# Two-layer conditioned transformer block with gated delta-rule, convolution, attention and feed-forward

A Trainium2 kernel in Tile, and a series of changes to it. Each change is traced through the code, then its result is given.

The Python classes record every instruction through `Program.record`, which gathers dependencies and tile users. `Program.order` then simulates the five engines, picks ready instructions by priority and gives each tagged tile a slot of its tag; `emit` writes the resulting sequence, and each slot is a separate one-buffer tag. The feed-forward products go through `mm3`, which takes each operand as a high and a low float32r part and adds three products in a PSUM bank. The even layer combines a gated delta rule with a conformer branch (`glu`, `conv31`, `conformer`), the odd layer holds attention, and `ffn` runs gated feed-forward sublayers while `fill` generators compute modulation vectors. Most working data lives in 46 `p4` pages of 128 by 1024 floats, reused when a tile's last user has been issued.

## The inputs

The reference program's inputs, by name, type and shape:

~~~text
x: float32 [1, 512, 1024]
c: float32 [1, 1024]
ctx: float32 [1, 256, 1024]
c_ctx: float32 [1024]
ada_w: float32 [2, 1024, 9216]
ada_b: float32 [2, 9216]
ln_g: float32 [2, 3, 1024]
ln_b: float32 [2, 3, 1024]
ffn_w_gu: float32 [2, 2, 1024, 5632]
ffn_w_down: float32 [2, 2, 2816, 1024]
even_w_in: float32 [1, 1024, 3088]
even_qkv_conv: float32 [1, 5, 1536]
gdn_a_log: float32 [1, 2, 4]
gdn_dt_bias: float32 [1, 2, 4]
gdn_out_norm: float32 [1, 128]
cf_dw_conv: float32 [1, 31, 512]
cf_dw_bias: float32 [1, 512]
cf_ln_g: float32 [1, 512]
cf_ln_b: float32 [1, 512]
even_w_out: float32 [1, 1024, 1024]
attn_w_in: float32 [1, 1024, 1536]
attn_q_norm: float32 [1, 128]
attn_k_norm: float32 [1, 128]
attn_w_out: float32 [1, 1024, 1024]
~~~

## The kernel

This version passes the check below. Parts that the changes do not touch are left out, as marked.

~~~python
import contextlib
import heapq
import math
import numpy as np
import concourse.bass as bass
import concourse.bacc as bacc
import concourse.tile as tile
from concourse import mybir
F32 = mybir.dt.float32
F32R = mybir.dt.float32r
I32 = mybir.dt.int32
AF = mybir.ActivationFunctionType
ALU = mybir.AluOpType
PSUM = bass.MemoryType.PSUM
DRAM = bass.MemoryType.DRAM
class Tile:
    def __init__(self, name, shape, dt, pool, tag):
        self.name, self.shape, self.dt, self.pool, self.tag = name, list(shape), dt, pool, tag
        self.first = self.last = self.made = self.slot = None
        self.left = 0
        self.seen = []
class View:
    __slots__ = ("tile", "ap", "how")
    def __init__(self, tile, ap, how=()):
        self.tile, self.ap, self.how = tile, ap, how
    @property
    def shape(self):
        return self.ap.shape
    @property
    def dtype(self):
        return self.ap.dtype
    def __getitem__(self, i):
        return View(self.tile, self.ap[i], self.how + (("__getitem__", (i,), {}),))
    def _do(self, f, *a, **k):
        return View(self.tile, getattr(self.ap, f)(*a, **k), self.how + ((f, a, k),))
    def rearrange(self, *a, **k):
        return self._do("rearrange", *a, **k)
    def bitcast(self, *a):
        return self._do("bitcast", *a)
    def to_broadcast(self, *a):
        return self._do("to_broadcast", *a)
    def real(self):
# ... lines 43 to 69 left out
class Op:
    __slots__ = ("n", "eng", "f", "a", "k", "deps", "outs", "wait", "est", "pri", "cost", "tiles", "start", "end", "at", "set", "lab", "bytes")
class Engine:
    def __init__(self, prog, name):
        self.prog, self.name = prog, name
    def __getattr__(self, f):
        return lambda *a, **k: self.prog.record(self.name, f, a, k)
SILU, EXP = 1, 2
SETS = {AF.Silu: SILU, AF.Exp: EXP, AF.Tanh: SILU | EXP}
def cols(v):
    return math.prod(v.shape[1:])
class Program:
    LAT = 0.2
    SAME = {"tensor": 0.0, "vector": 0.127, "scalar": 0.15, "gpsimd": 0.107, "sync": 0.2}
    WINDOW = 3.413
    def __init__(self, slots):
        self.dry = bacc.Bacc("TRN2", target_bir_lowering=False, num_devices=1)
        self.slots = slots
        self.ops, self.tiles, self.bias, self.labels = [], [], 0, []
        for e in ("tensor", "vector", "scalar", "gpsimd", "sync"):
            setattr(self, e, Engine(self, e))
    def tile(self, shape, dt, name, pool, tag=None):
# ... lines 92 to 94 left out
        return View(t, self.dry.dram_tensor(name, list(shape), dt).ap())
    @contextlib.contextmanager
    def rank(self, n):
        old, self.bias = self.bias, self.bias + n
        yield
        self.bias = old
    def record(self, eng, f, a, k):
        o = Op()
        o.n, o.eng, o.f, o.a, o.k = len(self.ops), eng, f, a, k
# ... lines 104 to 126 left out
        for t in o.tiles:
            t.left += 1
        o.deps = sorted(deps)
        o.pri = o.n + self.bias
        o.cost, o.set = self.price(o), 0
        if eng == "scalar":
            o.set = SETS.get(a[2], 0)
        self.ops.append(o)
        return o
    def price(self, o):
        a, f = o.a, o.f
        o.bytes = 0
        if f == "matmul":
            n = cols(a[2])
            if a[0].shape[0] == 32 and a[1].shape[0] == 128 and "skip_group_check" in o.k:
                return 0.02 + n * 0.0006
            if a[1].dtype == F32R:
                return 0.0025 + n * 0.000417 if n >= 256 else n * 0.00167
            return 0.01 + n * 0.00168
        if f == "transpose":
            return max(0.03, a[1].shape[0] * 0.00084)
        if f == "dma_start":
            o.bytes = math.prod(a[0].shape) * 4
            return 0.45
        n = cols(a[0])
        if f == "tensor_reduce":
            n = cols(a[1])
        psum = any(isinstance(v, View) and v.tile.pool == "psum" for v in a)
        if o.eng == "vector":
            two = sum(isinstance(v, View) for v in a) > 2
            if f in ("tensor_scalar", "memset", "tensor_copy") and not psum and not two:
                return 0.1 + n * 0.00054
            return 0.06 + n * 0.00105 + 0.063 * (f == "scalar_tensor_tensor")
        if o.eng == "scalar":
            return 0.13 + n * 0.00068 if psum else 0.15 + n * 0.00077 + 0.12 * isinstance(o.k.get("scale"), View)
        if f == "memset":
            return 0.03 + n * 0.0009
        return 0.36 + n * 0.0007 if f == "tensor_scalar" else 0.1 + n * 0.0021
    def order(self, look=30.0, reserve=1, ahead=30.0, patience=0.2, margin=600):
        ops = self.ops
        N = len(ops)
        users = [[] for _ in range(N)]
        for o in ops:
            o.wait, o.est, o.start = len(o.deps), 0.0, None
            for d in o.deps:
                users[d].append(o.n)
        for o in reversed(ops):
            for d in o.deps:
                ops[d].pri = min(ops[d].pri, o.pri)
        occ, free = {}, {}
        for tag, n in self.slots.items():
            occ[tag] = np.zeros(N + 1, np.int32)
            free[tag] = [(0.0, i) for i in range(n)]
        for t in self.tiles:
            if t.tag and t.first is not None:
                occ[t.tag][t.first:t.last + 1] += 1
        for tag, v in occ.items():
            if v.max() > self.slots[tag]:
                raise ValueError(f"{tag}: {v.max()} tiles live at instruction {v.argmax()} ({ops[v.argmax()].lab})")
        lines = []
        for key in (lambda o: (o.pri, o.n), lambda o: o.n):
            pos, x, mms = [0.0] * N, 0.0, []
            for o in sorted(ops, key=key):
                pos[o.n] = x
                x += o.cost if o.eng == "tensor" else 0.1 * o.cost
                if o.eng == "tensor":
                    mms.append(o.n)
            lines.append([pos, mms, 0])
# ... lines 195 to 198 left out
        idle = dict.fromkeys(engines, 0.0)
        wire, table, frontier, done = 0.0, 0, 0, 0
        held = []
        for o in ops:
            if not o.wait:
                heapq.heappush(soon[o.eng], (0.0, o.n))
        now = 0.0
        seq = []
        warm, busy, edge = False, 0.0, self.WINDOW
        def fits(o):
            far = look if o.deps and o.eng != "sync" else ahead
            if all(h < len(m) and p[o.n] > p[m[h]] + far for p, m, h in lines):
                return False
            for t in o.tiles:
                if t.tag and t.slot is None:
                    if not free[t.tag] or free[t.tag][0][0] > now:
                        return False
                    if t.first != frontier and frontier < t.first:
                        m = occ[t.tag][frontier:t.first].max()
                        if m + (reserve if o.eng == "sync" and t.tag in ("p4",) else 0) >= self.slots[t.tag]:
                            return False
            return True
        while done < N:
            moved = False
            for e in engines:
                if idle[e] > now:
                    continue
                s, r = soon[e], ready[e]
                while s and s[0][0] <= now:
                    n = heapq.heappop(s)[1]
                    heapq.heappush(r, (ops[n].pri, n))
                pick, aside, other = None, [], None
                tries = 0
                while r and tries < 60:
                    c = heapq.heappop(r)
                    o = ops[c[1]]
                    tries += 1
                    if not fits(o):
                        aside.append(c)
                        continue
                    if e == "scalar" and o.set and table and not o.set & table:
                        if other is None:
                            other = c
                            continue
                        aside.append(c)
                        continue
                    pick = c
                    break
                if other is not None:
                    if pick is None or pick[0] > other[0] + 250:
                        if pick is not None:
                            aside.append(pick)
                        pick = other
                    else:
                        aside.append(other)
                for c in aside:
                    heapq.heappush(r, c)
                if pick is None:
                    continue
                o = ops[pick[1]]
                if s and s[0][0] <= now + patience and ops[s[0][1]].pri + margin < pick[0] and fits(ops[s[0][1]]):
                    heapq.heappush(r, pick)
                    continue
                moved = True
                cost = o.cost
                if e == "scalar" and o.set:
                    if table and not o.set & table:
                        cost += 1.28
                        table = o.set
                    else:
                        table = o.set & table if table else o.set
                for t in o.tiles:
                    if t.tag and t.slot is None:
                        t.slot = heapq.heappop(free[t.tag])[1]
                        if frontier < t.first:
                            occ[t.tag][frontier:t.first] += 1
                if e == "tensor":
                    while now >= edge:
                        warm = busy > 0.75 * self.WINDOW or warm and busy > 0.33 * self.WINDOW
                        busy, edge = 0.0, edge + self.WINDOW
                    if not warm:
                        cost *= 2
                    busy += cost
                o.start = now
                o.at = len(seq)
                seq.append(o)
                idle[e] = now + cost
                o.end = now + cost
                if o.bytes:
                    wire = max(wire, now + 1.3) + o.bytes / 360e3 + 0.03
                    o.end = wire + 0.9
                done += 1
                for t in o.tiles:
                    t.left -= 1
                    end_of[t] = max(end_of.get(t, 0.0), o.end)
                    if t.left == 0 and t.tag:
                        heapq.heappush(free[t.tag], (end_of[t] + self.LAT, t.slot))
                        occ[t.tag][frontier:t.last + 1] -= 1
                for u in users[o.n]:
                    q = ops[u]
                    q.wait -= 1
                    q.est = max(q.est, o.end + (self.SAME[o.eng] if q.eng == o.eng else self.LAT + 0.08 * (q.eng == "tensor")))
                    if not q.wait:
                        heapq.heappush(soon[q.eng], (q.est, u))
                if e == "tensor":
# ... lines 304 to 317 left out
    def emit(self, tc, pools, seq):
# ... lines 319 to 321 left out
        with tc.manual_schedule():
            for o in seq:
                for t in o.tiles:
                    if t.made is None:
                        k = {"tag": f"{t.tag}{t.slot}", "bufs": 1} if t.tag else {}
                        t.made = pools[t.pool].tile(t.shape, t.dt, name=t.name, **k)
# ... lines 328 to 330 left out
CTX, LAT = 256, 512
NT = CTX + LAT
FF = 2816
NF = FF // 128
ALPHA = 4.0 ** 0.25
MAGIC = 1597463007.0
BIG = 1e30
C_ = (0, CTX, 1)
L_ = (CTX, LAT, 0)
L1 = (CTX, 256, 0)
L2 = (CTX + 256, 256, 0)
R_ADA = 100
class Feat:
    def __init__(self, net, K, dt=F32, ctx=True):
        page = lambda s: net.page(dt).rearrange("p (s n) -> p s n", s=s)
        self.C = [page(4) for _ in range(K // 4)] if ctx else None
        self.L = [page(2) for _ in range(K // 2)]
        self.K = K
    def groups(self, c0, n):
        if c0 < CTX:
            return [(4 * i, t[:, :, c0:c0 + n]) for i, t in enumerate(self.C)]
        return [(2 * i, t[:, :, c0 - CTX:c0 - CTX + n]) for i, t in enumerate(self.L)]
    def at(self, k, c0, n):
        t, s = (self.C, 4) if c0 < CTX else (self.L, 2)
        c0 -= 0 if c0 < CTX else CTX
        return t[k // s][:, k % s, c0:c0 + n]
    def pages(self):
        return (self.C or []) + self.L
class Net:
    SLOTS = {"b": 8, "p4": 46, "cA": 3, "cB": 3, "gate": 3, "nwt": 3, "lnS": 6, "gt": 5, "inv": 2, "ms": 8, "kv": 2, "qv": 4, "st": 4, "mx": 8}
    def __init__(self, io, out):
        self.nc, self.io, self.out = Program(self.SLOTS), io, out
    def bank(self):
        return self.nc.tile([128, 512], F32, "b", "psum", "b")
    def page(self, dt=F32):
        return self.nc.tile([128, 1024], dt, "p4", "work", "p4")
    def small(self, shape, tag):
        return self.nc.tile(shape, F32, tag, "work", tag)
    def const(self, shape, name, dt=F32):
        return self.nc.tile(shape, dt, name, "const")
    def dram(self, shape, name):
        return self.nc.tile(shape, F32, name, "dram")
    def mm3(self, ps, a, b, start, stop):
        mm = self.nc.tensor.matmul
        mm(ps, a[0], b[0], start=start, stop=False)
        mm(ps, a[0], b[1], start=False, stop=False)
        mm(ps, a[1], b[0], start=False, stop=stop)
    def halves(self, src, hi, lo):
        self.nc.scalar.activation(hi, src, AF.Copy)
        self.nc.vector.tensor_tensor(lo, src, hi.bitcast(F32), op=ALU.subtract)
# ... lines 381 to 420 left out
    def new_x(self):
        self.xh, self.xl = Feat(self, 8, F32R), Feat(self, 8, F32R)
    def x_pair(self, k, c0, n):
        return self.xh.at(k, c0, n), self.xl.at(k, c0, n)
# ... lines 425 to 448 left out
    def ada(self, l, blk):
# ... lines 450 to 462 left out
        P = 32 * nt
# ... lines 464 to 477 left out
    def ada_sum(self, l, i, conds=2):
# ... lines 479 to 481 left out
        for k in range(8):
            raw = self.page()
            nc.sync.dma_start(raw, w[k, :, 1024 * i:1024 * i + 1024])
            for m in range(conds):
                c = self.cond[:, k, m:m + 1]
                if k == 0:
                    acc.append(self.page())
                    nc.vector.tensor_scalar(acc[m], raw, c, None, op0=ALU.mult)
                else:
                    nc.vector.scalar_tensor_tensor(acc[m], raw, c, acc[m], op0=ALU.mult, op1=ALU.add)
            yield
        ps = self.bank()
        for e in range(2):
            for m in range(conds):
                q = conds * e + m
                nc.tensor.matmul(ps[32 * q:32 * q + 32, :], self.ones32, acc[m][:, 512 * e:512 * e + 512], start=True, stop=True, skip_group_check=True)
        P = 64 * conds
        sb = self.page()
        nc.scalar.activation(sb[0:P, 0:512], ps[0:P, :], AF.Copy)
        pt = self.bank()
        for j in range(4):
            nc.tensor.transpose(pt[:, 128 * j:128 * j + P], sb[0:P, 128 * j:128 * j + 128], self.ident[0:P, 0:P])
        for e in range(2):
            for m in range(conds):
                q = conds * e + m
                o = 8 * i + 4 * e
                nc.vector.tensor_tensor(self.mods[l][:, m, o:o + 4], pt.rearrange("p (j x) -> p x j", x=128)[:, 32 * q, :], self.adab[:, l, o:o + 4], op=ALU.add)
        yield
    def ada_sums(self, l, *mods):
        for i in mods:
            yield from self.ada_sum(l, i, self.conds(l, i))
    def conds(self, l, i):
        return 1 if l == 1 and i > 4 else 2
    def chunk(self, l, i):
        return self.mods[l][:, :, 8 * i:8 * i + 8]
    def coef(self, l, i, gb=None):
        nc = self.nc
        n = self.conds(l, i)
        t, s = (self.chunk(l, j)[:, 0:n] for j in (i, i + 1))
        A = self.small([128, 2, 8], "cA")[:, 0:n]
        nc.vector.tensor_scalar(A, s, 1.0, None, op0=ALU.add)
        if gb is None:
            return A, t
        B = self.small([128, 2, 8], "cB")[:, 0:n]
        g, b = (v[:, None, :].to_broadcast([128, n, 8]) for v in gb)
        nc.vector.tensor_tensor(B, A, b, op=ALU.mult)
        nc.vector.tensor_tensor(B, B, t, op=ALU.add)
        nc.vector.tensor_tensor(A, A, g, op=ALU.mult)
        return A, B
    def half_gate(self, l, i):
        n = self.conds(l, i)
        g = self.small([128, 2, 8], "gate")[:, 0:n]
        self.nc.vector.tensor_scalar(g, self.chunk(l, i)[:, 0:n], 0.5, None, op0=ALU.mult)
        return g
    def ln_cols(self, l, i):
        o = (l * 3 + i) * 8
        return (self.lngb[:, o:o + 8], self.lngb[:, 48 + o:48 + o + 8],
                self.lnag[:, o:o + 8], self.lnag[:, 48 + o:48 + o + 8])
    def rsqrt(self, y, v):
        nc = self.nc
        p, n = v.shape[0], v.shape[1]
        u = self.small([128, 128], "nwt")[0:p, 0:n]
        nc.vector.tensor_scalar(y.bitcast(I32), v.bitcast(I32), -0.5, MAGIC, op0=ALU.mult, op1=ALU.add)
        nc.vector.tensor_scalar(v, v, -0.5, None, op0=ALU.mult)
        for _ in range(3):
# ... lines 547 to 555 left out
    def normalize(self, groups, n, eps):
        nc = self.nc
        T = n // 128
        nk = sum(g.shape[1] for g in groups)
        inv = 1.0 / (128 * nk)
        def colsum(ps, src, k, R):
            for s in range(src.shape[1]):
                for c in range(T):
                    q = (k + s) % R * T + c
                    nc.tensor.matmul(ps[32 * q:32 * q + 32, 0:128], self.ones32, src[:, s, 128 * c:128 * c + 128],
                                     start=k + s < R, stop=k + s >= nk - R, skip_group_check=True)
            return k + src.shape[1]
        ps = self.bank()
        k = 0
        for g in groups:
            k = colsum(ps, g, k, 4 // T)
        S = self.small([128, 128], "lnS")
        nc.vector.tensor_scalar(S, ps[:, 0:128], inv, None, op0=ALU.mult)
        pm = self.spread(S, T)
        ps = self.bank()
        k = 0
        for g in groups:
            s = g.shape[1]
            nc.vector.tensor_tensor(g, g, pm[:, None, 0:n].to_broadcast([128, s, n]), op=ALU.subtract)
            sq = self.page()[:, 0:s * n].rearrange("p (s n) -> p s n", n=n)
            nc.scalar.activation(sq, g, AF.Square)
            k = colsum(ps, sq, k, 1)
        P = 32 * T
        V = self.small([128, 128], "lnS")
        R = self.small([128, 128], "lnS")
        nc.vector.tensor_scalar(V[0:P], ps[0:P, 0:128], inv, eps, op0=ALU.mult, op1=ALU.add)
        self.rsqrt(R[0:P], V[0:P])
        pr = self.spread(R[0:P], T)
        for g in groups:
            nc.vector.tensor_tensor(g, g, pr[:, None, 0:n].to_broadcast([128, g.shape[1], n]), op=ALU.mult)
    def normalize_x(self, c0, n):
        self.normalize([g for _, g in self.xa.groups(c0, n)], n, 1e-5)
    def modulate(self, c0, n, cond, A, B, ag, ab):
        nc = self.nc
        for (k, z), (_, h), (_, l) in zip(*(x.groups(c0, n) for x in (self.xa, self.xh, self.xl))):
# ... lines 596 to 604 left out
            else:
                for s in range(ns):
                    nc.gpsimd.tensor_scalar(z[:, s], z[:, s], ag[:, k + s:k + s + 1], ab[:, k + s:k + s + 1], op0=ALU.mult, op1=ALU.add)
    def residual(self, ps, m, c0, n, gate, cond):
        x = self.xa.at(m, c0, n)
        self.nc.vector.scalar_tensor_tensor(x, ps[:, 0:n], gate[:, cond, m:m + 1], x, op0=ALU.mult, op1=ALU.add)
    def ffn(self, l, i, head, body, tail, gate, then, fill, first=None):
        nc = self.nc
        wgu = self.io["ffn_w_gu"][l, i].rearrange("(k p) n -> p k n", p=128)
        wd = self.io["ffn_w_down"][l, i].rearrange("(k p) n -> k p n", p=128)
        ctx = body[0][0] < CTX
        hid = {}
        def U(j):
            if j % 2 == 0:
                hid[j // 2] = Feat(self, 4, F32R, ctx)
            return [self.weight(wgu[:, :, o + 128 * j:o + 128 * j + 128]) for o in (0, FF)]
        def Dn(g):
            return [self.weight(wd[j][:, None, :], 1024) for j in (2 * g, 2 * g + 1)]
        def up(j, chs, w):
            h = hid[j // 2]
            for c0, n, cond in chs:
                pg, pu = self.bank(), self.bank()
                for (hi, lo), ps in zip(w, (pg, pu)):
                    for k in range(8):
                        self.mm3(ps[:, 0:n], (hi[:, k, :], lo[:, k, :]), self.x_pair(k, c0, n), k == 0, k == 7)
                sg = self.page()[:, 0:n]
                nc.scalar.activation(sg, pg[:, 0:n], AF.Silu)
                nc.vector.tensor_tensor(sg, sg, pu[:, 0:n], op=ALU.mult)
                self.halves(sg, h.at(2 * (j % 2), c0, n), h.at(2 * (j % 2) + 1, c0, n))
        def down(g, chs, w):
            h = hid[g]
            for c0, n, cond in chs:
                for m in range(8):
                    ps = self.bank()
                    for e in range(2):
                        self.mm3(ps[:, 0:n], tuple(x[:, 0, 128 * m:128 * m + 128] for x in w[e]),
                                 (h.at(2 * e, c0, n), h.at(2 * e + 1, c0, n)), e == 0, e == 1)
                    self.residual(ps, m, c0, n, gate, cond)
        def extra(n):
            with nc.rank(R_ADA):
                for _ in range(n):
                    next(fill, None)
        G = NF // 2
        w0, w1 = U(0), U(1)
        for ch in head:
            up(0, [ch], w0)
            up(1, [ch], w1)
        if first:
            first()
        gate = self.half_gate(l, gate)
        for g in range(1, G):
            up(2 * g, body, U(2 * g))
            extra(2)
            down(g - 1, body, Dn(g - 1))
            extra(2)
            if g < G - 1:
                up(2 * g + 1, body, U(2 * g + 1))
                extra(2)
        for _ in fill:
            pass
        w = U(NF - 1)
        if then is None:
            d = self.last_weights(l, i, gate[:, 0, :])
            for ch in tail:
                up(NF - 1, [ch], w)
                for t in range((ch[0] - CTX) // 128, (ch[0] - CTX + ch[1]) // 128):
                    self.finish(d, hid[G - 1], t)
            return
        d = None
        for ch in tail:
            up(NF - 1, [ch], w)
            d = d or Dn(G - 1)
            for c in ([ch] if ch[1] == 256 else [(ch[0], 256, ch[2]), (ch[0] + 256, 256, ch[2])]):
                down(G - 1, [c], d)
                then(c)
R_CONV, N_CONF, N_TAPS = 2500, 4, 6
class Six:
    def __init__(self, net):
        self.pages = [net.page() for _ in range(3)]
    def __getitem__(self, t):
        return self.pages[t // 2][:, 512 * (t % 2):512 * (t % 2) + 512]
    def head(self, i, h):
        return self.pages[i].rearrange("p (t c) -> p t c", t=2)[:, :, 128 * h:128 * h + 128]
class Even:
    def even_params(self):
        nc, io = self.nc, self.io
        self.qw = self.const([128, 60], "qw")
        self.rows_to_cols(self.qw, [io["even_qkv_conv"][0].rearrange("j (i p) -> (j i) p", p=128)])
        self.dw = self.const([128, 124], "dw")
        self.rows_to_cols(self.dw, [io["cf_dw_conv"][0].rearrange("j (i p) -> (j i) p", p=128)])
        nc.vector.tensor_scalar(self.dw, self.dw, 0.5, None, op0=ALU.mult)
        self.cf = self.const([128, 13], "cf")
        self.rows_to_cols(self.cf, [io["cf_dw_bias"][0].rearrange("(i p) -> i p", p=128),
                                    io["cf_ln_g"][0].rearrange("(i p) -> i p", p=128),
                                    io["cf_ln_b"][0].rearrange("(i p) -> i p", p=128),
                                    io["gdn_out_norm"]])
        ab = self.const([128, 2, 8], "ab")
        nc.sync.dma_start(ab[:, 0, :], io["gdn_a_log"][0].rearrange("d h -> (d h)")[None, :].to_broadcast([128, 8]))
        nc.sync.dma_start(ab[:, 1, :], io["gdn_dt_bias"][0].rearrange("d h -> (d h)")[None, :].to_broadcast([128, 8]))
        nc.scalar.activation(ab[:, 0, :], ab[:, 0, :], AF.Exp)
        self.expa, self.dtb = ab[:, 0, :], ab[:, 1, :]
# ... lines 706 to 708 left out
        for d in range(2):
            s = 1 if d == 0 else -1
            for t, v, fill in ((self.cum[d], 1.0, 0.0), (self.incl[d], 0.0, -BIG)):
                nc.gpsimd.memset(t, v)
                nc.gpsimd.affine_select(t, t, pattern=[[s, 128]], compare_op=ALU.is_ge, fill=fill, base=0, channel_multiplier=-s)
            nc.gpsimd.memset(self.strict[d], 0.0)
            nc.gpsimd.affine_select(self.strict[d], self.strict[d], pattern=[[-s, 128]], compare_op=ALU.is_gt, fill=BIG, base=0, channel_multiplier=s)
        self.ones = self.const([128, 128], "ones")
        nc.vector.memset(self.ones, 1.0)
# ... lines 718 to 744 left out
    def gates(self):
# ... lines 746 to 754 left out
        T = lambda name: self.const([128, 6, 8], name)
# ... lines 756 to 797 left out
    def qkv(self, kind, h, dst):
# ... lines 799 to 810 left out
        for i, o in enumerate((0, 260, 516)):
            nc.scalar.activation(dst.head(i, h), acc[:, o:o + 256].rearrange("p (t n) -> p t n", n=128), AF.Silu)
    def inv_norm(self, src, dst):
        nc = self.nc
        ss = self.page()
        for t in range(0, 6, 2):
            sq = self.page()
            nc.scalar.activation(sq, src.pages[t // 2], AF.Square)
            v = sq.rearrange("p (t h n) -> p t h n", t=2, h=4)
            ps = self.bank()
            for h in range(4):
                nc.tensor.matmul(ps[32 * h:32 * h + 32, 0:256], self.ones32, v[:, :, h, :], start=True, stop=True, skip_group_check=True)
            nc.scalar.activation(ss[:, 128 * t:128 * t + 256], ps[:, 0:256], AF.Copy)
        v = self.small([128, 24], "inv")
        for o, n in ((0, 4), (4, 2)):
            ps = self.bank()
            for t in range(n):
                nc.tensor.transpose(ps[:, 128 * t:128 * t + 128], ss[:, 128 * (o + t):128 * (o + t) + 128], self.ident)
            nc.vector.tensor_scalar(v[:, 4 * o:4 * (o + n)].rearrange("p (t h) -> p t h", h=4),
                                    ps[:, 0:128 * n].rearrange("p (t h r) -> p t h r", t=n, r=32)[:, :, :, 0],
                                    1e-6, None, op0=ALU.add)
        self.rsqrt(dst, v)
    def glu(self, i):
        nc = self.nc
        bC, bL = self.proj(2576 + 128 * i)
        th = self.page()
        nc.scalar.activation(th[:, 0:256], bC[:, 0:256], AF.Tanh, scale=0.5)
        nc.scalar.activation(th[:, 256:768], bL, AF.Tanh, scale=0.5)
        bC, bL = self.proj(2064 + 128 * i)
        x = self.page()
        for o, n in ((0, 15), (271, 15), (798, 15)):
            nc.gpsimd.memset(x[:, o:o + n], 0.0)
        nc.vector.scalar_tensor_tensor(x[:, 15:271], th[:, 0:256], 1.0, bC[:, 0:256], op0=ALU.add, op1=ALU.mult)
        nc.vector.scalar_tensor_tensor(x[:, 286:798], th[:, 256:768], 1.0, bL, op0=ALU.add, op1=ALU.mult)
        self.gin.append(x)
    def conv31(self, i):
        nc = self.nc
        x = self.gin[i]
        a, p = self.page()[:, 0:783], self.page()[:, 0:783]
        tap = lambda j: (x[:, j:j + 783], self.dw[:, 4 * j + i:4 * j + i + 1])
        D = 31 - N_TAPS
        v, w = tap(0)
        nc.vector.tensor_scalar(a, v, w, None, op0=ALU.mult)
        v, w = tap(D)
        nc.scalar.activation(p, v, AF.Copy, scale=w)
        for j in range(D + 1, 31):
            v, w = tap(j)
            t = self.page()[:, 0:783]
            nc.scalar.activation(t, v, AF.Copy, scale=w)
            nc.gpsimd.tensor_tensor(p, p, t, op=ALU.add)
        for j in range(1, D):
            v, w = tap(j)
            nc.vector.scalar_tensor_tensor(a, v, w, a, op0=ALU.mult, op1=ALU.add)
        b = self.cf[:, i:i + 1]
        nc.vector.scalar_tensor_tensor(a, p, b, a, op0=ALU.add, op1=ALU.add)
        self.gin[i] = a
    def conformer(self):
        nc = self.nc
        self.ch, self.cl = Feat(self, 4, F32R), Feat(self, 4, F32R)
        for c0, n, _ in (C_, L_):
            o = c0 if c0 < CTX else c0 + 15
            X = [x[:, o:o + n] for x in self.gin]
            self.normalize([x[:, None, :] for x in X], n, 1e-5)
            for i, x in enumerate(X):
                nc.scalar.activation(x, x, AF.Silu, scale=self.cf[:, 4 + i:5 + i], bias=self.cf[:, 8 + i:9 + i])
                self.halves(x, self.ch.at(i, c0, n), self.cl.at(i, c0, n))
    def zgate(self, h):
        nc = self.nc
        bC, bL = self.proj(1536 + 128 * h)
        v = self.page()[:, 0:NT]
        nc.scalar.activation(v[:, 0:CTX], bC[:, 0:CTX], AF.Silu)
        nc.scalar.activation(v[:, CTX:NT], bL, AF.Silu)
        nc.gpsimd.tensor_scalar(v, v, self.cf[:, 12:13], 0.0, op0=ALU.mult, op1=ALU.add)
        nc.sync.dma_start(self.z[h], v)
    def token_major(self, src, dst, scale=None):
        nc = self.nc
        for t in range(6):
            ps = self.bank()
            for h in range(4):
                nc.tensor.transpose(self.hs(ps, h), self.hs(src[t], h), self.ident)
            if scale is None:
                nc.scalar.activation(dst[t], ps, AF.Copy)
            else:
                nc.vector.tensor_tensor(self.by_head(dst[t]), self.by_head(ps), self.over(scale[:, t, :]), op=ALU.mult)
    def feature_major(self, src, dst):
        nc = self.nc
        for t in range(6):
            ps = self.bank()
            for h in range(4):
                nc.tensor.transpose(self.hs(ps, h), self.hs(src[t], h), self.ident)
            nc.scalar.activation(dst[t], ps, AF.Copy)
    def hs(self, ap, h):
        return ap[:, 128 * h:128 * h + 128]
    def by_head(self, ap):
        return ap.rearrange("p (h n) -> p h n", h=4)
    def over(self, v):
        return v[:, :, None].to_broadcast([128, 4, 128])
    def each(self, m):
        return m[:, None, :].to_broadcast([128, 4, 128])
    def row(self, t, d):
        p = self.page()
# ... lines 912 to 914 left out
    def make_m(self, t, d, M):
        nc = self.nc
        p = self.row(t, d)
        E = p[:, 512:1024]
# ... lines 919 to 928 left out
    def solve16(self, M, d, n, res):
        nc = self.nc
        m = 4 * n
        P = 8 * m
# ... lines 933 to 940 left out
        A = pg[0:P, 0:256].rearrange("p (r c) -> p r c", c=16)
# ... lines 942 to 944 left out
        X = pg[0:P, 256:512].rearrange("p (r c) -> p r c", c=16)
        U = pg[0:P, 512:768].rearrange("p (r c) -> p r c", c=16)
        T = pg[0:P, 768:1024].rearrange("p (r c) -> p r c", c=16)
# ... lines 948 to 967 left out
    def spread16(self, v, dst):
        self.nc.gpsimd.tensor_tensor(dst.rearrange("p (h b c) -> p h b c", h=4, c=16),
                                     v[:, :, None, :].to_broadcast([128, 4, 8, 16]),
                                     self.same.rearrange("p (b c) -> p b c", c=16)[:, None, :, :].to_broadcast([128, 4, 8, 16]), op=ALU.mult)
# ... lines 972 to 985 left out
    def level(self, G, s):
        nc = self.nc
        U, X, Y, C = G["U"], G["X"], G["Y"], G["C"][s]
# ... lines 989 to 1000 left out
    def last_level(self, G):
        nc = self.nc
        t, d = G["id"]
        M, U, X, Y = G["M"], G["U"], G["X"], G["Y"]
        lo, hi = slice(0, 64), slice(64, 128)
        a, b = (lo, hi) if d == 0 else (hi, lo)
        sub = lambda v, h, p, c: v[p, 128 * h + c.start:128 * h + c.stop]
        kb = self.page()[:, 0:512]
        nc.gpsimd.tensor_tensor(self.by_head(kb), self.by_head(self.kt[t]), self.over(self.ebg[:, t, 4 * d:4 * d + 4]), op=ALU.mult)
        py = self.bank()
        for h in range(4):
            nc.tensor.matmul(sub(py, h, a, b), sub(M, h, b, a), sub(U, h, b, b), start=True, stop=True)
        nc.scalar.activation(self.by_head(Y)[a, :, b], self.by_head(py)[a, :, b], AF.Copy)
        pz = self.bank()
        for h in range(4):
            nc.tensor.matmul(sub(pz, h, a, b), sub(X, h, a, a), sub(Y, h, a, b), start=True, stop=True)
        nc.scalar.activation(self.by_head(U)[a, :, b], self.by_head(pz)[a, :, b], AF.Copy, scale=-1.0)
        pw = self.bank()
        for h in range(4):
            nc.tensor.matmul(self.hs(pw, h), self.hs(kb, h), self.hs(U, h), start=True, stop=True)
        nc.scalar.activation(G["nw"], pw, AF.Copy, scale=-1.0)
# ... lines 1022 to 1040 left out
    def step(self, G, first, last):
        nc = self.nc
        t, d = G["id"]
        S = self.S[d]
        pv = self.bank()
        for h in range(4):
            nc.tensor.matmul(self.hs(pv, h), self.hs(G["U"], h), self.hs(G["vb"], h), start=True, stop=first)
            if not first:
                nc.tensor.matmul(self.hs(pv, h), self.hs(G["nw"], h), self.hs(S, h), start=False, stop=True)
        vn = G["tmp"][:, 0:512]
        nc.scalar.activation(vn, pv, AF.Copy)
        if not last:
            pk = self.bank()
            for h in range(4):
                nc.tensor.matmul(self.hs(pk, h), self.hs(G["kt"], h), self.hs(vn, h), start=True, stop=True)
        po = self.bank()
        for h in range(4):
            if not first:
                nc.tensor.matmul(self.hs(po, h), self.hs(G["qe"], h), self.hs(S, h), start=True, stop=False)
            nc.tensor.matmul(self.hs(po, h), self.hs(G["at"], h), self.hs(vn, h), start=first, stop=True)
        if not last:
            for h in range(4):
                if first:
                    nc.vector.tensor_copy(self.hs(S, h), self.hs(pk, h))
                else:
                    nc.vector.scalar_tensor_tensor(self.hs(S, h), self.hs(S, h), self.egl[:, t, 4 * d + h:4 * d + h + 1], self.hs(pk, h),
                                                   op0=ALU.mult, op1=ALU.add)
        o = self.o[t]
        if t in self.seen:
            nc.vector.tensor_tensor(o, o, po, op=ALU.add)
            return True
        self.seen.add(t)
        nc.scalar.activation(o, po, AF.Copy)
        return False
    def merge(self, t):
# ... lines 1076 to 1092 left out
        for (k, h), (_, l) in zip(self.oh.groups(128 * t, 128), self.ol.groups(128 * t, 128)):
            self.halves(self.by_head(m)[:, k:k + h.shape[1]], h, l)
    def out_part(self, w, halves, ch, gate):
        c0, n, cond = ch
        for m in range(8):
# ... lines 1098 to 1102 left out
    def even(self, tail, then, fill):
# ... lines 1104 to 1116 left out
        self.feature_major(self.kt, self.kT)
        order = [[(0, 0), (1, 0), (2, 0), (1, 1), (0, 1), (5, 1)], [(3, 0), (4, 0), (5, 0), (4, 1), (3, 1), (2, 1)]]
        groups = {}
        def make(r, d):
            a, b = self.page(), self.page()
            M = [a[:, 0:512], a[:, 512:1024], b[:, 0:512]]
            ids = order[r][3 * d:3 * d + 3]
            for m, g in zip(M, ids):
                groups[g] = {"id": g, "M": m}
                self.make_m(*g, m)
            inv = self.solve16((a, M[2]), d, 3, b[:, 512:896])
            for n, g in enumerate(ids):
                groups[g]["inv"] = [x[:, n] for x in inv]
        self.gin = []
        for i in range(4):
            make(i // 2, i % 2)
            self.glu(i)
            with nc.rank(R_CONV):
                self.conv31(i)
        self.z = self.dram([4, 128, NT], "z")
        for h in range(4):
            self.zgate(h)
        vr = Six(self)
        for h in range(4):
            self.qkv(2, h, vr)
        self.vt = Six(self)
        self.token_major(vr, self.vt)
        self.qT = Six(self)
        for h in range(4):
            self.qkv(0, h, self.qT)
        self.inv_norm(self.qT, self.rq)
        nc.vector.tensor_scalar(self.rq, self.rq, 128.0 ** -0.5, None, op0=ALU.mult)
        self.rq = self.rq.rearrange("p (t h) -> p t h", h=4)
        self.o = Six(self)
        self.seen = set()
        S = self.page()
        self.S = [S[:, 0:512], S[:, 512:1024]]
        seq = [(0, 0), (1, 1), (1, 0), (0, 1), (2, 0), (5, 1), (3, 0), (4, 1), (4, 0), (3, 1), (5, 0), (2, 1)]
        done = []
        for n, g in enumerate(seq):
            G = groups[g]
            self.prepare(G)
            self.level(G, 16)
            self.level(G, 32)
            self.operands(G)
            self.last_level(G)
            if self.step(G, n < 2, n >= 10):
                done.append(g[0])
            if n == N_CONF:
                self.conformer()
        for _ in fill:
            pass
        gate = self.chunk(0, 5)
        self.xa = Feat(self, 8)
        for n, p in enumerate(self.xa.pages()):
            nc.sync.dma_start(self.pages_of(p), xd[n])
        wo = self.io["even_w_out"][0].rearrange("(k p) n -> k p n", p=128)
        w = [self.weight(wo[k][:, None, :], 1024) for k in range(4, 8)]
        for ch in (C_, L_):
            self.out_part(w, (self.ch, self.cl), ch, gate)
        self.oh, self.ol = Feat(self, 4, F32R), Feat(self, 4, F32R)
        for t in done:
# ... lines 1179 to 1181 left out
        for ch in tail:
            self.out_part(w, (self.oh, self.ol), ch, gate)
            then(ch)
    def pages_of(self, p):
        return p.rearrange("p s n -> p (s n)")
# ... lines 1187 to 1193 left out
R_OUT = 400
class Odd:
# ... lines 1196 to 1230 left out
    def rms(self, v, r):
        self.nc.vector.tensor_scalar(v, v, 1.0 / 128, 1e-6, op0=ALU.mult, op1=ALU.add)
        self.rsqrt(r, v)
    def tok_weights(self, cb):
        w = self.io["attn_w_in"][0].rearrange("(k p) n -> p k n", p=128)
        return [self.weight(w[:, k:k + 4, 256 * cb:256 * cb + 256], 256) for k in (0, 4)]
# ... lines 1237 to 1242 left out
    def keys(self):
# ... lines 1244 to 1246 left out
        K = []
# ... lines 1248 to 1289 left out
    def head(self, g, h, q, dst):
# ... lines 1291 to 1293 left out
        P = []
# ... lines 1295 to 1313 left out
        for c in range(6):
# ... lines 1315 to 1317 left out
            T = self.page(F32R)
# ... lines 1319 to 1322 left out
    def odd(self, tail, then, fill):
# ... lines 1324 to 1333 left out
        Q = self.queries(0)
# ... lines 1335 to 1349 left out
class Final:
# ... lines 1351 to 1361 left out
    def param_row(self, v):
        r = self.page()
        self.nc.sync.dma_start(r, v[None, :].to_broadcast([128, 1024]))
        return r
    def last_weights(self, l, i, gate):
        nc = self.nc
        g = self.rows(gate)
# ... lines 1369 to 1407 left out
R_START = 250
class Kernel(Even, Odd, Final, Net):
    def sub(self, l, i, mod):
        g, b, ag, ab = self.ln_cols(l, i)
        AB = []
        def then(ch):
            if not AB:
                AB.extend(self.coef(mod[0], mod[1], (g, b)))
            c0, n, cond = ch
            self.normalize_x(c0, n)
            self.modulate(c0, n, cond, AB[0], AB[1], ag, ab)
        return then
    def run(self):
# ... lines 1421 to 1427 left out
        A, B = self.coef(0, 0)
# ... lines 1429 to 1442 left out
    def emit(self, tc, ctx):
        pools = {"const": ctx.enter_context(tc.tile_pool(name="const", bufs=1)),
                 "work": ctx.enter_context(tc.tile_pool(name="work", bufs=1)),
                 "dram": ctx.enter_context(tc.tile_pool(name="scratch", bufs=1, space=DRAM)),
                 "psum": ctx.enter_context(tc.tile_pool(name="psum", bufs=1, space=PSUM))}
        self.nc.emit(tc, pools, self.nc.order())
_INS = ["x", "c", "ctx", "c_ctx", "ada_w", "ada_b", "ln_g", "ln_b", "ffn_w_gu", "ffn_w_down",
# ... lines 1450 to 1452 left out
def kernel(**inputs):
# ... lines 1454 to 1458 left out
    io = {k[3:-5]: nc.dram_tensor(k, a.shape, mybir.dt.from_np(a.dtype), kind="ExternalInput").ap() for k, a in arrays.items()}
    out = nc.dram_tensor("out_0_dram", (1, LAT, 1024), F32, kind="ExternalOutput").ap()
# ... lines 1461 to 1467 left out
~~~

## The check

Each version is built for the chip and then run in the instruction-level simulator with its race detector on. The run must end, and the outputs must be finite and agree with the reference within bounds. A version can fail by a data race (a PSUM bank conflict among them), a semaphore race, a deadlock, NaN or inf, wrong values, a read of memory that it has not written, or a refusal by the build. The simulator fills memory that was never written with NaN and refuses most reads of bytes that still belong to an earlier tile. Tile gives a tile its slot at its first write; tiles of one tag take their slots in the order in which the code first writes them, while other ready work may be reordered; a deadlock over slots is found when the kernel is built.

## Change 1, to the kernel above

~~~diff
--- before.py
+++ after.py
@@ -162,7 +162,7 @@
         if f == "memset":
             return 0.03 + n * 0.0009
         return 0.36 + n * 0.0007 if f == "tensor_scalar" else 0.1 + n * 0.0021
-    def order(self, look=30.0, reserve=1, ahead=30.0, patience=0.2, margin=600):
+    def order(self, look=30.0, reserve=1, ahead=30.0):
         ops = self.ops
         N = len(ops)
         users = [[] for _ in range(N)]
@@ -256,9 +256,6 @@
                 if pick is None:
                     continue
                 o = ops[pick[1]]
-                if s and s[0][0] <= now + patience and ops[s[0][1]].pri + margin < pick[0] and fits(ops[s[0][1]]):
-                    heapq.heappush(r, pick)
-                    continue
                 moved = True
                 cost = o.cost
                 if e == "scalar" and o.set:
~~~

The change drops the patience and margin parameters of order, and with them the branch that put a picked instruction back when a more urgent one was about to become ready. Two things are to be checked: whether order, issuing each pick at once, still finds slots of every tag for all instructions, and whether the time now still advances whenever no engine issues.

`order` raises a `ValueError` unless the tiles live at each recorded instruction fit `SLOTS`; that count uses neither removed name. A tile that starts early passes `fits` only if the largest `occ[t.tag][frontier:t.first]` is below the slot number, and then adds one to that range. A slot returns to `free` only at `t.left == 0`, when the tile's last user is already in `seq`. Tiles that begin at `frontier` skip the range test and are counted in `occ` from the start, so a slot remains for them whichever picks went before. Each instruction enters `soon` once, when `wait` reaches zero, so `seq` respects `deps`.

The removed branch stood between the search and `moved = True`. It put the pick back into `r`, took no slot and left the engine idle. Every pick now runs on to `done += 1`. A round without an issue needs engines that are busy or that met `if pick is None:`, so the deletion removes one kind of idle round and adds none. The call `self.nc.order()` passes no argument.

Verdict: it passes the check.

Result: the version passed the check.

## Change 2, on top of change 1

~~~diff
--- before.py
+++ after.py
@@ -162,7 +162,7 @@
         if f == "memset":
             return 0.03 + n * 0.0009
         return 0.36 + n * 0.0007 if f == "tensor_scalar" else 0.1 + n * 0.0021
-    def order(self, look=30.0, reserve=1, ahead=30.0):
+    def order(self, look=40.0, reserve=2, ahead=25.0):
         ops = self.ops
         N = len(ops)
         users = [[] for _ in range(N)]
@@ -229,9 +229,11 @@
                     heapq.heappush(r, (ops[n].pri, n))
                 pick, aside, other = None, [], None
                 tries = 0
-                while r and tries < 60:
+                while r and tries < 100:
                     c = heapq.heappop(r)
                     o = ops[c[1]]
+                    if o.start is not None:
+                        continue
                     tries += 1
                     if not fits(o):
                         aside.append(c)
@@ -253,6 +255,10 @@
                         aside.append(other)
                 for c in aside:
                     heapq.heappush(r, c)
+                if pick is None and frontier < N:
+                    o = ops[frontier]
+                    if o.eng == e and not o.wait and o.est <= now and fits(o):
+                        pick = (o.pri, o.n)
                 if pick is None:
                     continue
                 o = ops[pick[1]]
@@ -674,7 +680,7 @@
             for c in ([ch] if ch[1] == 256 else [(ch[0], 256, ch[2]), (ch[0] + 256, 256, ch[2])]):
                 down(G - 1, [c], d)
                 then(c)
-R_CONV, N_CONF, N_TAPS = 2500, 4, 6
+R_CONV, N_CONF = 2500, 4
 class Six:
     def __init__(self, net):
         self.pages = [net.page() for _ in range(3)]
@@ -842,24 +848,11 @@
         self.gin.append(x)
     def conv31(self, i):
         nc = self.nc
-        x = self.gin[i]
-        a, p = self.page()[:, 0:783], self.page()[:, 0:783]
+        x, a = self.gin[i], self.page()[:, 0:783]
         tap = lambda j: (x[:, j:j + 783], self.dw[:, 4 * j + i:4 * j + i + 1])
-        D = 31 - N_TAPS
-        v, w = tap(0)
-        nc.vector.tensor_scalar(a, v, w, None, op0=ALU.mult)
-        v, w = tap(D)
-        nc.scalar.activation(p, v, AF.Copy, scale=w)
-        for j in range(D + 1, 31):
-            v, w = tap(j)
-            t = self.page()[:, 0:783]
-            nc.scalar.activation(t, v, AF.Copy, scale=w)
-            nc.gpsimd.tensor_tensor(p, p, t, op=ALU.add)
-        for j in range(1, D):
-            v, w = tap(j)
-            nc.vector.scalar_tensor_tensor(a, v, w, a, op0=ALU.mult, op1=ALU.add)
-        b = self.cf[:, i:i + 1]
-        nc.vector.scalar_tensor_tensor(a, p, b, a, op0=ALU.add, op1=ALU.add)
+        nc.vector.tensor_scalar(a, *tap(0), self.cf[:, i:i + 1], op0=ALU.mult, op1=ALU.add)
+        for j in range(1, 31):
+            nc.vector.scalar_tensor_tensor(a, *tap(j), a, op0=ALU.mult, op1=ALU.add)
         self.gin[i] = a
     def conformer(self):
         nc = self.nc
~~~

The change sets new limits in order, adds a fallback that picks the instruction at frontier and a skip of started ones, and makes conv31 one vector chain that adds the bias first. Two things are to be checked: whether an instruction issued through the fallback is never issued again from ready, and whether conv31 still sums all 31 taps and the bias once into a.

The fallback takes `ops[frontier]` without popping it, so its pair can stay in `r`. Issuing sets `o.start = now`. When the old pair is popped later, `if o.start is not None: continue` drops it before `tries`, `fits` or `aside` see it. `seq.append(o)`, `t.left -= 1` and each user's `q.wait -= 1` thus happen once for it. The higher `reserve` and the shorter `ahead` only postpone, and what the wider `look` admits must still pass the slot test: `reserve` is read solely where `t.first != frontier`, so a page that begins at `frontier` needs just a free slot.

`tap(j)` gives `x[:, j:j + 783]` and weight column `4 * j + i`. The first instruction computes tap 0 times its weight plus `self.cf[:, i:i + 1]`, writing all 783 columns of `a`. `range(1, 31)` adds 30 more products onto `a`, so 31 taps and one bias. The last tap ends at column 813, and `glu` fills 15 + 256 + 15 + 512 + 15 = 813 columns. `self.gin[i] = a` keeps context at 0:256 and latents at 271:783, which `o = c0 if c0 < CTX else c0 + 15` selects.

Verdict: it passes the check.

Result: the version passed the check.

## Change 3, on top of change 1

~~~diff
--- before.py
+++ after.py
@@ -865,10 +865,9 @@
         nc = self.nc
         self.ch, self.cl = Feat(self, 4, F32R), Feat(self, 4, F32R)
         for c0, n, _ in (C_, L_):
-            o = c0 if c0 < CTX else c0 + 15
-            X = [x[:, o:o + n] for x in self.gin]
-            self.normalize([x[:, None, :] for x in X], n, 1e-5)
-            for i, x in enumerate(X):
+            self.normalize([x[:, None, c0:c0 + n] for x in self.gin], n, 1e-5)
+            for i in range(4):
+                x = self.gin[i][:, c0:c0 + n]
                 nc.scalar.activation(x, x, AF.Silu, scale=self.cf[:, 4 + i:5 + i], bias=self.cf[:, 8 + i:9 + i])
                 self.halves(x, self.ch.at(i, c0, n), self.cl.at(i, c0, n))
     def zgate(self, h):
@@ -1144,6 +1143,7 @@
         self.inv_norm(self.qT, self.rq)
         nc.vector.tensor_scalar(self.rq, self.rq, 128.0 ** -0.5, None, op0=ALU.mult)
         self.rq = self.rq.rearrange("p (t h) -> p t h", h=4)
+        self.conformer()
         self.o = Six(self)
         self.seen = set()
         S = self.page()
~~~

The change makes conformer slice self.gin at c0 for both ranges, without the offset of 15, and adds a call of it before self.o is made. Two things are to be checked: whether columns c0 to c0 + n of each self.gin page hold that range's conv31 outputs, and whether self.gin still holds unnormalized conv31 outputs at every call of conformer in even.

`glu` lays out 15 zeros, context at 15:271, 15 zeros, latents at 286:798 and 15 zeros. In `conv31` output column c sums `x` columns c to c + 30, centred on c + 15. Context outputs therefore stand at 0:256 of `a` and latent outputs at 271:783; columns 256:271 are centred on the gap. `conformer` now takes `c0:c0 + n`, which for `L_` is 256:768. Latent token t gets the output of token t - 15, the first 15 get sums over the gap, and the last 15 outputs are never read. Every column was written, so the numbers are finite, and `self.halves` stores them under the wrong tokens.

`normalize` changes its groups in place, and `nc.scalar.activation(x, x, AF.Silu, ...` overwrites them again. The new call is recorded before the loop, while `if n == N_CONF:` still calls at step 4. That second call normalizes SiLU outputs and rebinds `self.ch` and `self.cl`, the pair `out_part` reads. The shift enters at the first call; the second call then spoils the context columns too. The residual stream receives wrong values.

Verdict: it gives wrong values.

Result: the version gave wrong values.

~~~text
output 0 (1, 512, 1024): relative error 9.067e-01 (under 2e-2 is asked for); farthest at (0, 289, 1012): 0.3504754304885864 for -9.806497573852539
~~~

## Change 4, on top of change 2

~~~diff
--- before.py
+++ after.py
@@ -162,7 +162,7 @@
         if f == "memset":
             return 0.03 + n * 0.0009
         return 0.36 + n * 0.0007 if f == "tensor_scalar" else 0.1 + n * 0.0021
-    def order(self, look=40.0, reserve=2, ahead=25.0):
+    def order(self, look=30.0, reserve=1, ahead=30.0):
         ops = self.ops
         N = len(ops)
         users = [[] for _ in range(N)]
@@ -229,11 +229,9 @@
                     heapq.heappush(r, (ops[n].pri, n))
                 pick, aside, other = None, [], None
                 tries = 0
-                while r and tries < 100:
+                while r and tries < 60:
                     c = heapq.heappop(r)
                     o = ops[c[1]]
-                    if o.start is not None:
-                        continue
                     tries += 1
                     if not fits(o):
                         aside.append(c)
@@ -255,10 +253,6 @@
                         aside.append(other)
                 for c in aside:
                     heapq.heappush(r, c)
-                if pick is None and frontier < N:
-                    o = ops[frontier]
-                    if o.eng == e and not o.wait and o.est <= now and fits(o):
-                        pick = (o.pri, o.n)
                 if pick is None:
                     continue
                 o = ops[pick[1]]
@@ -519,22 +513,20 @@
         return self.mods[l][:, :, 8 * i:8 * i + 8]
     def coef(self, l, i, gb=None):
         nc = self.nc
-        n = self.conds(l, i)
-        t, s = (self.chunk(l, j)[:, 0:n] for j in (i, i + 1))
-        A = self.small([128, 2, 8], "cA")[:, 0:n]
+        t, s = self.chunk(l, i), self.chunk(l, i + 1)
+        A = self.small([128, 2, 8], "cA")
         nc.vector.tensor_scalar(A, s, 1.0, None, op0=ALU.add)
         if gb is None:
             return A, t
-        B = self.small([128, 2, 8], "cB")[:, 0:n]
-        g, b = (v[:, None, :].to_broadcast([128, n, 8]) for v in gb)
-        nc.vector.tensor_tensor(B, A, b, op=ALU.mult)
+        B = self.small([128, 2, 8], "cB")
+        g, b = gb
+        nc.vector.tensor_tensor(B, A, b[:, None, :].to_broadcast([128, 2, 8]), op=ALU.mult)
         nc.vector.tensor_tensor(B, B, t, op=ALU.add)
-        nc.vector.tensor_tensor(A, A, g, op=ALU.mult)
+        nc.vector.tensor_tensor(A, A, g[:, None, :].to_broadcast([128, 2, 8]), op=ALU.mult)
         return A, B
     def half_gate(self, l, i):
-        n = self.conds(l, i)
-        g = self.small([128, 2, 8], "gate")[:, 0:n]
-        self.nc.vector.tensor_scalar(g, self.chunk(l, i)[:, 0:n], 0.5, None, op0=ALU.mult)
+        g = self.small([128, 2, 8], "gate")
+        self.nc.vector.tensor_scalar(g, self.chunk(l, i), 0.5, None, op0=ALU.mult)
         return g
     def ln_cols(self, l, i):
         o = (l * 3 + i) * 8
@@ -680,7 +672,7 @@
             for c in ([ch] if ch[1] == 256 else [(ch[0], 256, ch[2]), (ch[0] + 256, 256, ch[2])]):
                 down(G - 1, [c], d)
                 then(c)
-R_CONV, N_CONF = 2500, 4
+R_CONV = 800
 class Six:
     def __init__(self, net):
         self.pages = [net.page() for _ in range(3)]
@@ -848,20 +840,21 @@
         self.gin.append(x)
     def conv31(self, i):
         nc = self.nc
-        x, a = self.gin[i], self.page()[:, 0:783]
-        tap = lambda j: (x[:, j:j + 783], self.dw[:, 4 * j + i:4 * j + i + 1])
-        nc.vector.tensor_scalar(a, *tap(0), self.cf[:, i:i + 1], op0=ALU.mult, op1=ALU.add)
+        x, acc = self.gin[i], self.page()
+        a = acc[:, 0:783]
+        nc.vector.tensor_scalar(a, x[:, 0:783], self.dw[:, i:i + 1], None, op0=ALU.mult)
         for j in range(1, 31):
-            nc.vector.scalar_tensor_tensor(a, *tap(j), a, op0=ALU.mult, op1=ALU.add)
-        self.gin[i] = a
+            nc.vector.scalar_tensor_tensor(a, x[:, j:j + 783], self.dw[:, 4 * j + i:4 * j + i + 1], a, op0=ALU.mult, op1=ALU.add)
+        b = self.cf[:, i:i + 1]
+        nc.scalar.activation(x[:, 0:256], acc[:, 0:256], AF.Identity, bias=b)
+        nc.scalar.activation(x[:, 256:768], acc[:, 271:783], AF.Identity, bias=b)
     def conformer(self):
         nc = self.nc
         self.ch, self.cl = Feat(self, 4, F32R), Feat(self, 4, F32R)
         for c0, n, _ in (C_, L_):
-            o = c0 if c0 < CTX else c0 + 15
-            X = [x[:, o:o + n] for x in self.gin]
-            self.normalize([x[:, None, :] for x in X], n, 1e-5)
-            for i, x in enumerate(X):
+            self.normalize([x[:, None, c0:c0 + n] for x in self.gin], n, 1e-5)
+            for i in range(4):
+                x = self.gin[i][:, c0:c0 + n]
                 nc.scalar.activation(x, x, AF.Silu, scale=self.cf[:, 4 + i:5 + i], bias=self.cf[:, 8 + i:9 + i])
                 self.halves(x, self.ch.at(i, c0, n), self.cl.at(i, c0, n))
     def zgate(self, h):
@@ -1137,6 +1130,7 @@
         self.inv_norm(self.qT, self.rq)
         nc.vector.tensor_scalar(self.rq, self.rq, 128.0 ** -0.5, None, op0=ALU.mult)
         self.rq = self.rq.rearrange("p (t h) -> p t h", h=4)
+        self.conformer()
         self.o = Six(self)
         self.seen = set()
         S = self.page()
@@ -1152,8 +1146,6 @@
             self.last_level(G)
             if self.step(G, n < 2, n >= 10):
                 done.append(g[0])
-            if n == N_CONF:
-                self.conformer()
         for _ in fill:
             pass
         gate = self.chunk(0, 5)
~~~

The change resets order without fallback or skip, makes coef and half_gate work on both conditions, has conv31 write back into x, and records conformer before self.o is made. Two things are to be checked: whether both conditions of self.mods[l] are written for every chunk that coef and half_gate read, and whether order can place all p4 tiles with conformer recorded there.

`conds(l, i)` returns 1 for `l == 1 and i > 4`, and `ada_sums` hands that number to `ada_sum`. There `for m in range(conds)` covers m = 0 alone, so `self.mods[l][:, m, o:o + 4]` is written for condition 0 only; the eight columns of condition 1 stay unwritten for each such chunk of layer 1. `chunk` returns both conditions. `coef` now feeds the whole `s` to `nc.vector.tensor_scalar(A, s, 1.0, None, op0=ALU.add)`, and `half_gate` reads all of `self.chunk(l, i)`. For layer 1 with i above 4, half of the 2 × 8 columns read were never written, and the simulator refuses the read.

The other place is not what decides: `conformer` is recorded once, its six pages replace the four of `self.gin`, and its slices 0:256 and 256:768 match what `conv31` writes back into `x`.

Whatever the read returned would land only in condition 1 of `A`, `B` or the gate. The version it starts from cut these tiles to one condition there, so no consumer indexes the second.

Verdict: it reads memory that it has not written, or goes out of bounds.

Result: the version read memory that it had not written, or went out of bounds.

~~~text
RuntimeError: Attempt to read data for sbuf tensor mods1_8_11868 (id: 979) accessed memory that's partially uninitialized
~~~
